# A change to a kernel

A Trainium2 kernel in raw Bass. Each change is traced through the code before it is run; then its result is given, and at the end why.

## The inputs

From the reference program:

~~~python
D_MODEL = 2048
BATCH = 1
SEQ = 256
DEPTH = 1
GRID_W = 64
NA_HEADS = 8
NA_HEAD_DIM = 128
NA_WIDTH = NA_HEADS * NA_HEAD_DIM
NA_MAX_ROWS = 8
NA_COLS = 16
S5_GROUP = 16
S5_GROUPS = 64
S5_WIDTH = S5_GROUP * S5_GROUPS
S5_STATE = 64
D_FF = 256 * (-(-8 * D_MODEL // (3 * 256)))
IN_COLS = 3 * NA_WIDTH + S5_WIDTH + 2 * D_MODEL
LN_EPS = 1e-5
DEEPNORM_ALPHA = (2.0 * DEPTH) ** 0.25
DEEPNORM_BETA = (8.0 * DEPTH) ** -0.25
kernel_name = "hybrid_natten_s5_gated_deepnorm"
_drawn_inputs = setup_inputs
def setup_inputs(seed: int = 0) -> dict:
    key = jax.random.key(seed)
    ks = jax.random.split(key, 32)
    f32 = jnp.float32
    L = DEPTH
    nrm = lambda k, shape, sc: jax.random.normal(k, shape, f32) * sc
    n = jnp.arange(S5_STATE, dtype=f32)
    return {
        "x": nrm(ks[0], (BATCH, SEQ, D_MODEL), 1.0),
        "w_in": nrm(ks[1], (L, D_MODEL, IN_COLS), D_MODEL ** -0.5),
        "b_gate": nrm(ks[2], (L, 2 * D_MODEL), 0.02),
        "na_rpb": nrm(ks[3], (L, NA_HEADS, 2 * NA_MAX_ROWS - 1, 2 * NA_COLS - 1), 0.1),
        "w_na_out": nrm(ks[4], (L, NA_WIDTH, D_MODEL), NA_WIDTH ** -0.5),
        "s5_a_re": -0.5 + nrm(ks[5], (L, 2, S5_GROUPS, S5_STATE), 0.01),
        "s5_a_im": math.pi * n + nrm(ks[6], (L, 2, S5_GROUPS, S5_STATE), 0.01),
        "s5_log_dt": jax.random.uniform(ks[7], (L, 2, S5_GROUPS), f32, math.log(1e-3), math.log(1e-1)),
        "s5_b_re": nrm(ks[8], (L, 2, S5_GROUPS, S5_STATE, S5_GROUP), (2 * S5_GROUP) ** -0.5),
        "s5_b_im": nrm(ks[9], (L, 2, S5_GROUPS, S5_STATE, S5_GROUP), (2 * S5_GROUP) ** -0.5),
        "s5_c_re": nrm(ks[10], (L, 2, S5_GROUPS, S5_GROUP, S5_STATE), (2 * S5_STATE) ** -0.5),
        "s5_c_im": nrm(ks[11], (L, 2, S5_GROUPS, S5_GROUP, S5_STATE), (2 * S5_STATE) ** -0.5),
        "s5_d": nrm(ks[12], (L, S5_GROUPS, S5_GROUP), 1.0),
        "w_glu": nrm(ks[13], (L, S5_WIDTH, S5_WIDTH), S5_WIDTH ** -0.5),
        "b_glu": nrm(ks[14], (L, S5_WIDTH), 0.02),
        "w_s5_out": nrm(ks[15], (L, S5_WIDTH, D_MODEL), S5_WIDTH ** -0.5),
        "w_out": nrm(ks[16], (L, D_MODEL, D_MODEL), DEEPNORM_BETA * D_MODEL ** -0.5),
        "ln1_g": 1.0 + nrm(ks[17], (L, D_MODEL), 0.02),
        "ln1_b": nrm(ks[18], (L, D_MODEL), 0.02),
        "w_ffn_gate": nrm(ks[19], (L, D_MODEL, D_FF), D_MODEL ** -0.5),
        "w_ffn_up": nrm(ks[20], (L, D_MODEL, D_FF), D_MODEL ** -0.5),
        "w_ffn_down": nrm(ks[21], (L, D_FF, D_MODEL), DEEPNORM_BETA * D_FF ** -0.5),
        "ln2_g": 1.0 + nrm(ks[22], (L, D_MODEL), 0.02),
        "ln2_b": nrm(ks[23], (L, D_MODEL), 0.02),
    }
def setup_inputs(seed=0):
    import zlib
    import numpy as np
    out = dict(_drawn_inputs(seed))
    spreads = {}
    factors = {'b_gate': 52.792,
     'na_rpb': 8.0,
     's5_a_re': 64.0,
     's5_a_im': 60.592,
     's5_log_dt': 62.0,
     's5_b_re': 64.0,
     's5_b_im': 64.0,
     's5_c_re': 64.0,
     's5_c_im': 64.0,
     'b_glu': 56.612,
     'ln1_g': 2.712,
     'ln1_b': 2.726,
     'ln2_g': 8.015,
     'ln2_b': 8.153}
    for name, (base, spread) in spreads.items():
        noise = np.random.default_rng([zlib.crc32(name.encode()), seed]).standard_normal(out[name].shape)
        drawn = base * np.exp(spread * noise) if base else spread * noise
        out[name] = __import__('jax').numpy.asarray(drawn.astype(out[name].dtype))
    for name, factor in factors.items():
        out[name] = (out[name] * factor).astype(out[name].dtype)
    return out
~~~

## The kernel

This version passes the check below. Parts that the changes do not touch are left out, as marked.

~~~python
from contextlib import ExitStack
import numpy as np
import concourse.bass as bass
from concourse import mybir
F32 = mybir.dt.float32
F32R = mybir.dt.float32r
I32 = mybir.dt.int32
ALU = mybir.AluOpType
ACT = mybir.ActivationFunctionType
AX = mybir.AxisListType
P = 128
T = 256
TT = T // P
D = 2048
KD = D // P
HEADS = 8
DH = 128
GRID_W = 64
ROWS = T // GRID_W
NA_ROWS = 8
WIN = 16
# ... lines 22 to 27 left out
DFF = 5632
KF = DFF // P
# ... lines 30 to 36 left out
HC = 1024
RAW = 4
SPL = 3
PER_F = 12
TILES = 8
Q = 4
NB = T // Q
# ... lines 44 to 46 left out
BAND, SHIFT = 160, 96
TOK = np.arange(T).reshape(ROWS, GRID_W).T.reshape(-1)
# ... lines 49 to 55 left out
H_WO = H_S5O + KD
H_FF = H_WO + 4 * (KD // 2)
H_DN = H_FF + 4 * KF
H_END = H_DN + 4 * (KF // 2)
# ... lines 60 to 62 left out
N_WO = N_S5O + KD
N_FF = N_WO + 8
N_DN = N_FF + 2 * KF
U_ORDER = [(0, 0), (1, 0), (2, 0), (0, 1), (1, 1), (2, 1)] + [(n, h) for n in range(3, KS) for h in range(2)]
FF_ORDER = [(0, 0), (1, 0), (2, 0), (3, 0), (0, 1), (1, 1), (2, 1), (3, 1), (4, 0), (4, 1), (5, 0), (5, 1)]
LN2_DVE, LN2_POOL = [0, 1, 2, 4, 5, 6], [3, 7]
LN2_BANKS = (0, 1, 2, 3, 6, 7)
U_EVAC = [i + LAG for i, (_, h) in enumerate(U_ORDER) if h == 1]
EXP_C = [1 / 2, 1 / 6, 1 / 24, 1 / 120, 1 / 720, 1 / 5040]
SIN_C = [-1 / 6, 1 / 120, -1 / 5040, 1 / 362880, -1 / 39916800, 1 / 6227020800]
COS_C = [-1 / 2, 1 / 24, -1 / 720, 1 / 40320, -1 / 3628800, 1 / 479001600]
# ... lines 74 to 79 stand in the diff
    with ctx:
        B0 = (nc.sbuf_base + 63) // 32 * 32
        def at(name, shape, dt, kb):
            return nc.alloc_sbuf_tensor_at(name, shape, dt, offset=B0 + int(kb * 1024))
        def sem(name):
            return ctx.enter_context(nc.semaphore(name))
        raw = at("raw", [P, RAW, HC], F32, 0)
        whi = at("whi", [P, SPL, HC], F32R, 16)
        wlo = at("wlo", [P, SPL, HC], F32R, 28)
        act16 = at("act16", [P, KD, 2, T], F32R, 40)
        ident = at("ident", [P, P], F32, 72)
        col = at("col", [P, 80], F32, 72.75)
        stats = at("stats", [P, TT, 4, 6], F32, 73.125)
        lnm = at("lnm", [P, TT, 8], F32, 73.375)
# ... lines 94 to 99 left out
        vout = at("vout", [P, TT, 512], F32, 122)
# ... lines 101 to 124 left out
        vcur = at("vcur", [P, 2, TT, DH], F32, 206.25)
        qk = at("qk", [P, 2, 2, T], F32, 208.25)
        bm = at("bm", [P, 2, TT, BAND], F32, 212.25)
        S = at("S", [P, TT, T + SHIFT], F32, 214.75)
        PT = at("PT", [P, TT, BAND], F32, 217.5)
        sm = at("sm", [P, 4, TT], F32, 220.25)
        act8b = at("act8b", [P, KS, 2, T], F32R, 130)
        mid = at("mid", [P, KF, 2, T], F32R, 74)
        hp = at("hp", [P, TT, D], F32, 162)
        lnrow = at("lnrow", [P, 2, D], F32, 178)
# ... lines 135 to 140 stand in the diff
        usum = at("usum", [P, 2, T], F32, 204)
        ps = [ctx.enter_context(nc.psum_tensor(f"bank{i}", [P, 512], F32)) for i in range(8)]
        VB, YB, AB, WB = 3, 5, 6, 7
        u_dram = nc.dram_tensor("u_dram", [P, KS, T], F32, kind="Internal").ap()
        lam_dram = nc.dram_tensor("lam_dram", [Q - 1, 2 * KS, 2, 4, 2 * NS], F32, kind="Internal").ap()
# ... lines 146 to 148 left out
        hi_ready, lo_ready, w_used = sem("hi_ready"), sem("lo_ready"), sem("w_used")
        uv_copied, loop_copied, res_added = sem("uv_copied"), sem("loop_copied"), sem("res_added")
# ... lines 151 to 182 left out
        stat_ready, sqrt_loaded, var_ready, sd_ready, ln_step, norm_ready = (
            sem(n) for n in ("stat_ready", "sqrt_loaded", "var_ready", "sd_ready", "ln_step", "norm_ready"))
        hT_odd, norm_second = sem("hT_odd"), sem("norm_second")
        hT_psum, hT_f32, hT_hi, hT_lo, h_step = (sem(n) for n in ("hT_psum", "hT_f32", "hT_hi", "hT_lo", "h_step"))
# ... lines 187 to 196 left out
        def bank_of(n):
            if n < N_V:
                return n
            if n < N_LOOP:
                return (0, 1, 2, 5)[n - N_V]
            if n < N_NA1:
                return n % 3
            if n < N_WO:
                return (0, 1, 2, 3, 4, 7)[(n - N_NA1) % 6]
            if n < N_FF:
                return (5, 6, 4, 7, 0, 1, 2, 3)[n - N_WO]
            if n < N_DN:
                return (n - N_FF) % 6
            return (6 + n - N_DN) % 8
        def bank_before(n):
            return next((o for o in range(n - 1, -1, -1) if bank_of(o) == bank_of(n)), None)
        def taken(n):
# ... lines 214 to 217 left out
            if n < N_WO:
                return x_summed, n - N_NA1 + 1
            if n < N_FF:
                return res_added, n - N_WO + 1
            if n < N_DN:
                return (g_silu, mid_ready)[(n - N_FF) % 2], (n - N_FF) // 2 + 1
            return res_added, 8 + n - N_DN + 1
        def in_blocks(v):
            return v.rearrange("p (j r b) -> p j r b", j=Q, r=ROWS)
        def from_tokens(v):
            return v.rearrange("p (b j r) -> p j r b", j=Q, r=ROWS)
        def in_tokens(v):
# ... lines 230 to 235 stand in the diff
            return (ga if o < 4 else gs)[:, 2 * f + o % 2, :]
        @block.sync
        def _(sp):
            def load(m, c):
                if not (isinstance(m, int) and 12 * m + c < RAW):
# ... lines 241 to 254 left out
            def stage_bias(f):
                sp.dma_start(bm[:, f % 2, :, :], bias[f, :, :].rearrange("p (t n) -> p t n", t=TT)
# ... lines 257 to 275 left out
            sp.dma_start(col[:, :], cols).then_inc(col_landed, 16)
# ... lines 277 to 314 left out
            for c in range(H_NA1, H_S5O + KD):
                if c == H_S5O:
                    sp.wait_ge(ys_lo, 2)
                if c in (H_S5O, H_S5O + 2, H_S5O + 4, H_S5O + 6):
                    b = slice(256 * (c - H_S5O), 256 * (c - H_S5O) + 512)
                    sp.dma_start(hp[:, :, b], xtok[:, b].rearrange("(t p) n -> p t n", p=P)).then_inc(xtok_landed, 16)
                if c in (H_S5O + 8, H_S5O + 11):
                    n = (c - H_S5O - 8) // 3
                    sp.dma_start(lnrow[:, n, :], lnrows[n:n + 1, :].to_broadcast([P, D])).then_inc(ln1_landed, 16)
# ... lines 324 to 327 left out
            c0 = H_FF + 4
# ... lines 329 to 332 left out
            sp.dma_start(lnrow[:, 0, :], lnrows[2:3, :].to_broadcast([P, D])).then_inc(ln2_landed, 16)
            sp.dma_start(lnrow[:, 1, 1536:D], lnrows[3:4, 1536:D].to_broadcast([P, 512])).then_inc(ln2_landed, 16)
# ... lines 335 to 340 left out
            for n, i in enumerate(LN2_DVE):
                sp.wait_ge(ln2_dve, n + 1)
                t, b = i // 4, slice(i % 4 * 512, i % 4 * 512 + (256 if i == LN2_DVE[5] else 512))
                sp.dma_start(out[t * P:(t + 1) * P, b], hp[:, t, b]).then_inc(stored, 16)
            t, b = LN2_DVE[5] // 4, slice(LN2_DVE[5] % 4 * 512 + 256, LN2_DVE[5] % 4 * 512 + 512)
            sp.wait_ge(ln2_dve, 7)
            sp.dma_start(out[t * P:(t + 1) * P, b], hp[:, t, b]).then_inc(stored, 16)
# ... lines 348 to 350 left out
        def _(pool):
            pool.memset(ident[:, :], 0.0).then_inc(const_step, 1)
# ... lines 353 to 360 left out
            pool.memset(lnm[:, :, 7:8], 1.0).then_inc(ones_ready, 1)
# ... lines 362 to 423 left out
            pool.wait_ge(hT_psum, 8)
# ... lines 425 to 440 left out
        def _(act):
            def split_hi(m, c):
                act.wait_ge(raw_landed[c % RAW], 48 * m + 16 * (c // RAW + 1))
                if not (isinstance(m, int) and 12 * m + c < SPL):
                    act.wait_ge(w_used, 12 * m + (c - SPL + 1))
                act.activation(whi[:, c % SPL, :], raw[:, c % RAW, :], ACT.Copy).then_inc(hi_ready, 1)
# ... lines 447 to 450 left out
            def turn_sign(f):
                act.wait_ge(bs_staged, 16 * f + 16)
                act.activation(bs[:, 1, :, :], bs[:, 1, :, :], ACT.Copy, scale=-1.0).then_inc(bs_turned, 1)
            def keep_lam():
                act.wait_ge(lam_turned, 1)
                v = ps[WB][:, :].rearrange("p (a r n) -> p a r n", a=2, r=2)
                for r in range(2):
                    act.activation(lamT[:, :, :, r, :], v[:, :, r, :].rearrange("p a (g n) -> p a g n", g=2), ACT.Copy,
                                   scale=(1.0, -1.0)[r]).then_inc(lam_kept, 1)
# ... lines 460 to 470 left out
            def decay_row(f):
# ... lines 472 to 476 left out
                act.activation(rr[:, :, 1:NB], r4[:, TILES * f:TILES * f + TILES].rearrange("p (t o) -> p t o", o=1)
                               .to_broadcast([P, TILES, NB - 1]), ACT.Copy).then_inc(r_ready, 1)
            def mirror(f):
                h = NB // 2
                act.wait_ge(tab_ready, 2 * f + 2)
                act.activation(ef[:, 0, :, 0:h], ef[:, 0, :, NB - 1:h - 1:-1], ACT.Copy).then_inc(e_mirror, 1)
                act.activation(ef[:, 2, :, 0:h], ef[:, 2, :, NB - 1:h - 1:-1], ACT.Copy, scale=-1.0).then_inc(e_mirror, 1)
                act.wait_ge(e_mirror, 2 * f + 2)
                act.activation(ef[:, 1::2, :, :].rearrange("p e t n -> p e (t n)"),
                               ef[:, 2:3, :, :].rearrange("p e t n -> p e (t n)").to_broadcast([P, 2, TILES * NB]), ACT.Copy,
                               scale=-1.0).then_inc(e_ready, 1)
            def keep_lags(f):
# ... lines 489 to 491 left out
                act.activation(lags[:, :, :].rearrange("p m n -> p (m n)"), ps[WB][:, 0:224], ACT.Copy).then_inc(w_evac, 1)
# ... lines 493 to 496 left out
            def cross_in(t, c):
                act.wait_ge(w_used, c + 1)
                act.activation(in_blocks(u[:, t, :]), from_tokens(ps[bank_of(N_U + t)][:, T:2 * T]), ACT.Copy).then_inc(in_cross, 1)
            act.dma_start(scratch[:, 0:3, :], params).then_inc(par_landed, 16)
            for i in range(XP):
                act.wait_ge(x_landed[i], 16)
                act.activation(act16[:, 2 * i:2 * i + 2, 0, :], xraw[:, 2 * i:2 * i + 2, :], ACT.Copy).then_inc(x_hi, 1)
                if i < 2:
                    act.wait_ge(raw_landed[0] if i else half_landed, 16)
                    act.activation(whi[:, 0, 512 * i:512 * i + 512], raw[:, 0, 512 * i:512 * i + 512], ACT.Copy
                                   ).then_inc(hi_ready if i else half_hi, 1)
# ... lines 508 to 535 left out
            def softmax_norm(f):
                act.wait_ge(sum_inv, f + 1)
                for t in range(TT):
                    act.activation(S[:, t, 0:BAND], S[:, t, 0:BAND], ACT.Copy, scale=sm[:, 3, t:t + 1]).then_inc(p_ready, 1)
# ... lines 540 to 544 left out
            def pt_copy(f):
# ... lines 546 to 548 left out
                act.activation(PT[:, :, :], ps[AB][:, :].rearrange("p (t n) -> p t n", t=TT)[:, :, 0:BAND], ACT.Copy).then_inc(pt_ready, 1)
            def attn_hi(f):
                act.wait_ge(pv_done, f + 1)
                act.activation(act8a[:, f, 0, :], ps[AB][:, 0:T], ACT.Copy).then_inc(att_hi, 1)
            def loop_copy(f, o):
                act.wait_ge(w_used, PER_F * f + (H_LOOP + 2 * o + 2))
                if o < 2 and f >= 2:
                    act.wait_ge(sc_ready, f - 1)
                act.activation(loop_home(f, o), ps[bank_of(N_LOOP + o)][:, T:2 * T], ACT.Copy).then_inc(loop_cross, 1)
            for f in range(HEADS):
                for j in range(PER_F):
# ... lines 560 to 569 left out
                    if f == 0:
                        if j == 0:
                            mirror(0)
                        if j == 1:
                            act.wait_ge(w_used, H_V + 16)
                            act.wait_ge(v_stored[0], 16)
                            for t in range(TT):
                                act.activation(vout[:, t, :], ps[bank_of(N_V + 2 + t)][:, :], ACT.Copy).then_inc(uv_copied, 1)
# ... lines 578 to 602 left out
            def cross(n, used):
                act.wait_ge(w_used, used)
# ... lines 605 to 614 left out
                act.activation(xsum[:, k % 4, :], ps[bank_of(n)][:, T:2 * T], ACT.Copy).then_inc(x_cross, 1)
            act.wait_ge(col_landed, 16)
            for j in range(8):
# ... lines 618 to 628 left out
                if j in (2, 3):
                    b = j - 2
                    act.wait_ge(gelu_done, b + 1)
                    act.activation(act8b[:, 4 * b:4 * b + 4, 0, :], u[:, 4 * b:4 * b + 4, :], ACT.Copy).then_inc(ys_hi, 1)
# ... lines 633 to 636 left out
                if j >= 4:
                    for t in (2 * j - 8, 2 * j - 7):
                        g = ga[:, t, :]
                        act.activation(g, g, ACT.Sigmoid, bias=col[:, t:t + 1]).then_inc(ga_sig, 1)
# ... lines 641 to 646 left out
            def glu_split(t):
                act.wait_ge(glu_y, t + 1)
                act.activation(in_tokens(act8b[:, t, 0, :]), from_blocks(u[:, t, :]), ACT.Copy).then_inc(glu_hi, 1)
            def mix_split(t):
                act.wait_ge(mix_ready, t + 1)
                act.activation(act16[:, t, 0, :], ga[:, t, :], ACT.Copy).then_inc(mix_hi, 1)
            for j in range(8):
                split_hi(0, H_GLU + j)
                t = 8 + j
                act.activation(ga[:, t, :], ga[:, t, :], ACT.Sigmoid, bias=col[:, t:t + 1]).then_inc(ga_sig, 1)
# ... lines 657 to 662 left out
            for j in range(8):
# ... lines 664 to 670 left out
                if j == 3:
                    act.wait_ge(w_used, H_NA2)
# ... lines 673 to 675 left out
                for t in (2 * j, 2 * j + 1):
                    act.activation(gs[:, t, :], gs[:, t, :], ACT.Sigmoid, bias=col[:, 16 + t:17 + t]).then_inc(gs_sig, 1)
            for j in range(KD):
                split_hi(0, H_S5O + j)
# ... lines 680 to 682 left out
            for j in range(32):
                split_hi(0, H_WO + j)
                if j < LAG_P:
                    cross(N_WO - LAG_P + j, H_WO - LAG_P + j + 1)
                if j < LAG_P + 1:
                    mix_split(KD - LAG_P - 1 + j)
            def load_sqrt(e):
                if e > 0:
                    act.wait_ge(sqrt_loaded, e)
                act.activation(lnm[:, 0, 5:6], eps1[:, :], ACT.Sqrt).then_inc(sqrt_loaded, 1)
            def mid_split_hi(n, b):
                act.wait_ge(mid_ready, n + 1)
                act.activation(mid[:, bass.ds(n, 1), 0, :], ev2[:, b:b + 1, :], ACT.Copy).then_inc(mid_hi, 1)
            def cross_gate(m, i, b, c):
                act.wait_ge(w_used, 12 * m + (H_FF + c + 1))
                act.activation(gsum[:, b, :], ps[bank_of(N_FF + 2 * i)][:, T:2 * T], ACT.Copy).then_inc(g_cross, 1)
            def cross_up(n, i, b, used):
                act.wait_ge(w_used, used)
                if not isinstance(n, int) or n >= 2:
                    act.wait_ge(mid_ready, n - 1)
                act.activation(usum[:, b, :], ps[bank_of(N_FF + (2 * i + 1) % 6)][:, T:2 * T], ACT.Copy).then_inc(u_cross, 1)
            def gate(n, i, b):
                act.wait_ge(g_summed, n + 1)
                if not isinstance(n, int) or n >= 3:
                    act.wait_ge(mid_ready, n - 2)
                act.activation(ev[:, i, :], gsum[:, b, :], ACT.Silu).then_inc(g_silu, 1)
# ... lines 709 to 737 stand in the diff
                    cross_gate(0, 0, 0, 4)
                if c == 7:
                    gate(0, 0, 0)
                    cross_up(0, 0, 0, H_FF + 6)
                if c == 8:
                    mid_split_hi(0, 0)
                    cross_gate(0, 1, 1, 6)
                if c == 9:
                    gate(1, 1, 1)
                    cross_up(1, 1, 1, H_FF + 8)
# ... lines 748 to 751 left out
            def ff(m, p, count=3):
                for i in range(count):
                    for q in range(4):
                        split_hi(m, H_FF + 4 * i + q)
                        if q == 0:
                            gate(3 * m + i - 1, (i - 1) % 3, (p + i + 1) % 2)
                        if q == 1:
                            cross_up(3 * m + i - 1, (i - 1) % 3, (p + i + 1) % 2, 12 * m + (H_FF + 4 * i))
# ... lines 760 to 764 left out
            with act.Fori(1, KF // 6) as m:
                ff(2 * m, 0)
                ff(2 * m + 1, 1)
            ff(KF // 3, 0, KF % 3)
# ... lines 769 to 780 left out
            act.wait_ge(ln_step, 4)
            root(1, 0)
            for t in range(TT):
# ... lines 784 to 786 left out
                act.activation(mrow[0:2, t, :], ps[4][0:2, t * P:(t + 1) * P], ACT.Copy).then_inc(mrow_ready, 1)
                act.wait_ge(ln_step, 6 + 2 * t)
                v = hp[:, t, 1536:D]
                act.activation(v, v, ACT.Identity, scale=lnm[:, t, 2:3], bias=lnm[:, t, 6:7]).then_inc(ln2_norm, 1)
                if t == 0:
                    root(1, 1)
            for n, i in enumerate(LN2_POOL):
                t, b = i // 4, slice(i % 4 * 512, i % 4 * 512 + 512)
                act.wait_ge(ln2_pool, n + 1)
                act.dma_start(out[t * P:(t + 1) * P, b], hp[:, t, b]).then_inc(pool_stored, 16)
        @block.vector
        def _(dve):
            def split_lo(m, c):
                dve.wait_ge(hi_ready, 12 * m + (c + 1))
                dve.tensor_tensor(wlo[:, c % SPL, :], raw[:, c % RAW, :], whi[:, c % SPL, :].bitcast(F32), ALU.subtract
                                  ).then_inc(lo_ready, 1)
            def low(o, full, hi, s):
                dve.tensor_tensor(o, full, hi.bitcast(F32), ALU.subtract).then_inc(s, 1)
# ... lines 805 to 929 left out
            def form_b(f, part):
                br, bi = (bt[:, i:i + 1, :, :].to_broadcast([P, 2, TILES, NS]) for i in range(2))
                rows = lrow[:, :, :, :, :].rearrange("p d q r n -> p r (d q) n")
                first = pt[:, :, :].rearrange("p (r a) n -> p r (a n)", r=2)
                w = wb[:, :, :, :].rearrange("p r t n -> p r (t n)")
                if part == 0:
# ... lines 936 to 941 left out
                    dve.tensor_tensor(pt[:, :, :].rearrange("p (r a) (b n) -> p r (a b) n", r=2, n=NS), br, rows, ALU.mult).then_inc(bp_prod, 1)
                    dve.tensor_tensor(tmp[:, :, 0:512].rearrange("p r (t n) -> p r t n", n=NS), bi, rows[:, ::-1, :, :], ALU.mult).then_inc(bp_prod, 1)
# ... lines 944 to 949 left out
            def table(f):
                rows = base[:, TILES * f:TILES * f + TILES, :]
# ... lines 952 to 998 left out
            for i in range(XP):
                dve.wait_ge(x_hi, i + 1)
                low(act16[:, 2 * i:2 * i + 2, 1, :], xraw[:, 2 * i:2 * i + 2, :], act16[:, 2 * i:2 * i + 2, 0, :], x_lo)
                if i < 2:
                    b = slice(512 * i, 512 * i + 512)
                    dve.wait_ge(hi_ready if i else half_hi, 1)
# ... lines 1005 to 1007 left out
            for j in range(3, H_V + LAG):
                split_lo(0, j)
                if j in U_EVAC:
                    t = U_EVAC.index(j)
                    dve.wait_ge(in_cross, t + 1)
                    dve.tensor_tensor(in_blocks(u[:, t, :]), from_tokens(ps[bank_of(N_U + t)][:, 0:T]), in_blocks(u[:, t, :]), ALU.add).then_inc(uv_copied, 1)
                parameters(j)
            for j in range(LAG, 16):
# ... lines 1016 to 1023 left out
                if j == 8 + LAG:
                    dve.wait_ge(w_used, H_V + 8)
                    for t in range(TT):
                        dve.tensor_copy(vout[:, t, :], ps[bank_of(N_V + t)][:, :]).then_inc(uv_copied, 1)
# ... lines 1028 to 1079 left out
            def loop_add(f, o):
                v = loop_home(f, o)
                dve.wait_ge(loop_cross, 6 * f + o + 1)
                dve.tensor_tensor(v, ps[bank_of(N_LOOP + o)][:, 0:T], v, ALU.add).then_inc(loop_copied, 1)
# ... lines 1084 to 1113 left out
            def add_cross(n):
                k = n - N_NA1
                dve.wait_ge(x_cross, k + 1)
                dve.tensor_tensor(xsum[:, k % 4, :], ps[bank_of(n)][:, 0:T], xsum[:, k % 4, :], ALU.add).then_inc(x_summed, 1)
# ... lines 1118 to 1185 left out
            def add_residual(n, h, t, b):
                if b == 3 and t == 0:
                    dve.wait_ge(first_row, 1 if n < N_DN else 2)
                else:
                    dve.wait_ge(w_used, h + 1)
                v = hp[:, t, b * 512:(b + 1) * 512]
                dve.scalar_tensor_tensor(out=v, in0=v, scalar=ALPHA, in1=ps[bank_of(n)][:, :], op0=ALU.mult, op1=ALU.add
                                         ).then_inc(res_added, 1)
            def block_stats(n, t, b):
                dve.wait_ge(*taken(n))
                dve.bn_stats(stats[:, t, b, :], hp[:, t, b * 512:(b + 1) * 512]).then_inc(stat_ready, 1)
            def times_gain(t, b):
                v = hp[:, t, b * 512:(b + 1) * 512]
                dve.wait_ge(stat_ready, 8 + 2 * b + t + 1)
                dve.tensor_tensor(v, v, lnrow[:, 0, b * 512:(b + 1) * 512], ALU.mult).then_inc(ln2_gain, 1)
            def variance(ln, t):
                dve.wait_ge(stat_ready, 8 * ln + 7 + t)
                dve.bn_aggr(lnm[:, t, 0:2], stats[:, t, :, :].rearrange("p a b -> p (a b)")).then_inc(var_ready, 1)
            def scale_shift(ln, t):
                o = 6 if ln else 3
                dve.wait_ge(sd_ready, 2 * ln + t + 1)
                dve.reciprocal(lnm[:, t, 2:3], lnm[:, t, 4:5]).then_inc(ln_step, 1)
                dve.wait_ge(ln_step, 4 * ln + 2 * t + 1)
                dve.scalar_tensor_tensor(out=lnm[:, t, o:o + 1], in0=lnm[:, t, 0:1], scalar=-1.0, in1=lnm[:, t, 2:3],
                                         op0=ALU.mult, op1=ALU.mult).then_inc(ln_step, 1)
            for j in range(32):
                split_lo(0, H_WO + j)
# ... lines 1213 to 1218 left out
                if j % 8 == 1 and j > 8:
                    for t in range(TT):
                        b = j // 8 - 1
                        residual(N_WO + 2 * b + t, H_WO + 8 * b + 7, t, b)
            def normalise(b, rows):
# ... lines 1224 to 1258 stand in the diff
                        split_lo(m, H_FF + 4 * i + q)
                        if q == 1:
                            up(3 * m + i - 1, (i - 1) % 3, (p + i + 1) % 2)
                        if q == 3:
                            gate_sum(3 * m + i, i, (p + i) % 2)
                            mid_low(3 * m + i - 1, (i - 1) % 3)
            def gate_sum(n, i, b):
                dve.wait_ge(g_cross, n + 1)
                dve.tensor_tensor(gsum[:, b, :], ps[bank_of(N_FF + 2 * i)][:, 0:T], gsum[:, b, :], ALU.add
                                  ).then_inc(g_summed, 1)
            def up(n, i, b):
                dve.wait_ge(u_cross, n + 1)
                dve.tensor_tensor(usum[:, b, :], ps[bank_of(N_FF + (2 * i + 1) % 6)][:, 0:T], usum[:, b, :], ALU.add
# ... lines 1272 to 1275 left out
            def mid_low(n, r):
                dve.wait_ge(mid_hi, n + 1)
                low(mid[:, bass.ds(n, 1), 1, :], ev2[:, r:r + 1, :], mid[:, bass.ds(n, 1), 0, :], mid_lo)
            for c in range(4, 12):
                split_lo(0, H_FF + c)
# ... lines 1281 to 1297 left out
            def dn_evac(b):
                for t in range(TT):
                    residual(N_DN + 2 * b + t, H_DN + 22 * b + 21, t, b)
            for c in range(4 * (KF // 2)):
                split_lo(0, H_DN + c)
                if c == 1:
                    up(KF - 1, (KF - 1) % 3, (KF - 1) % 2)
                if c == 3:
                    mid_low(KF - 1, (KF - 1) % 3)
# ... lines 1307 to 1313 left out
            residual(N_DN + 6, H_DN + 87, 0, 3)
            variance(1, 0)
            scale_shift(1, 0)
            residual(N_DN + 7, H_DN + 87, 1, 3)
            variance(1, 1)
            for n, i in enumerate(LN2_DVE):
                t, b = i // 4, slice(i % 4 * 512, i % 4 * 512 + 512)
# ... lines 1321 to 1324 left out
                for h in range(2 if n == 5 else 1):
                    w = 256 if n == 5 else 512
                    v = hp[:, t, b.start + h * w:b.start + (h + 1) * w]
                    dve.scalar_tensor_tensor(out=v, in0=v, scalar=lnm[:, t, 2:3], in1=ps[LN2_BANKS[n]][:, h * w:(h + 1) * w],
                                             op0=ALU.mult, op1=ALU.add).then_inc(ln2_dve, 1)
        @block.tensor
# ... lines 1331 to 1343 stand in the diff
                mm.then_inc(w_used, 1)
            def prod_b(c, act, k0, banks, start, stop):
                s = c % SPL
                for n in range(2 * TT):
                    t, i = n % 2, n // 2
                    hi, lo = (w[:, s, i * 512:(i + 1) * 512] for w in (whi, wlo))
                    a = act[:, k0 + i, 0, t * P:(t + 1) * P]
                    b = act[:, k0 + i, 1, t * P:(t + 1) * P]
                    pe.matmul(banks[t][:, :], a, hi, start=start and i == 0, stop=False)
# ... lines 1353 to 1359 stand in the diff
                        s = c % SPL
# ... lines 1361 to 1366 stand in the diff
                            pe.matmul(banks[t][:, :], a, hi, start=False, stop=False)
                            pe.matmul(banks[t][:, :], a, lo, start=False, stop=False)
# ... lines 1369 to 1376 stand in the diff
                o = bank_before(n)
                if o is not None:
                    pe.wait_ge(*taken(o))
            def x_split(kt):
                if kt % 2 == 0:
                    pe.wait_ge(x_lo, kt // 2 + 1)
                if kt == 4:
                    wait_split(0, 0)
            def keep_busy(bank, count):
                for i in range(count):
                    pe.matmul(bank[:, 0:T], S[:, 0, 0:P], S[:, 0, 0:T], start=True, stop=True)
            pe.wait_ge(warm_ready, 1)
            keep_busy(ps[7], 7)
            for j, (n, h) in enumerate(U_ORDER):
# ... lines 1391 to 1396 left out
                prod_w(0, j, act16, 8 * h, 8, ps[bank_of(N_U + n)], h == 0, h == 1,
                       x_split if n == 0 else None)
            def turn_lam():
# ... lines 1400 to 1402 left out
                for i in range(4):
                    mm = pe.transpose(ps[WB][:, i * P:(i + 1) * P],
                                      lp[:, i % 2, i // 2 * 2:i // 2 * 2 + 2, :].rearrange("p n g -> p (n g)"), ident[:, :])
                mm.then_inc(lam_turned, 1)
            def blocks(f):
# ... lines 1408 to 1413 left out
                for d in range(2):
                    for r in range(2):
                        for q in range(4):
                            c = cp[:, f % 2, r, 4 * d + q, 0:Q, :]
                            mm = pe.matmul(ps[WB][32 * q:32 * q + 32, (0 if d else 96):(128 if d else 224)], bs[:, r, 4 * d + q, :],
                                           c[:, ::-1, :] if d else c, start=d == 0 and r == 0, stop=d == 1 and r == 1,
                                           skip_group_check=True)
                mm.then_inc(w_round, 1)
            def s5_in(f):
# ... lines 1423 to 1428 left out
                for first in range(2):
                    for n in range(8):
                        q, r = n // 2, n % 2
                        o = r * 4 * NB + q * NB
                        for d in range(2):
                            g = slice(64, 128) if first != d else slice(0, 64)
                            ut = u4[g, f % 2, q, ::-1] if d else u4[g, f % 2, q, :]
                            mm = pe.matmul(ps[VB + d][g, o:o + NB], wb[g, r, 4 * d + q, :], ut, start=True, stop=True)
                            if first == 1 and n == 7:
                                mm.then_inc(v_ready, 1)
            def s5_out(f, d):
# ... lines 1440 to 1450 left out
                for j in range(Q):
                    for r in range(2):
                        for q in range(4):
                            s = sb[:, d, r, q * NB:q * NB + NB - 1]
                            lo = j * NB + (0 if d else 1)
                            mm = pe.matmul(ps[YB][32 * q:32 * q + 32, lo:lo + NB - 1],
                                           cp[:, f % 2, r, 4 * d + q, Q - j if d else j + 1, :], s[:, ::-1] if d else s,
                                           start=False, stop=d == 1 and j == Q - 1 and r == 1, skip_group_check=True)
                mm.then_inc(y_done, 1)
            def scores(f):
# ... lines 1461 to 1463 left out
                for t in range(TT):
                    mm = pe.matmul(ps[AB][:, t * BAND:(t + 1) * BAND], qk[:, f % 2, 0, t * P:(t + 1) * P],
                                   qk[:, f % 2, 1, t * SHIFT:t * SHIFT + BAND],
                                   start=True, stop=True)
                mm.then_inc(sc_ready, 1)
            def transposes(f):
# ... lines 1470 to 1474 left out
                mm = pe.transpose(ps[AB][:, BAND + P:BAND + T], flat[:, T + P:2 * T], ident[:, :])
                mm.then_inc(tr_ready, 1)
            def attend(f):
                pe.wait_ge(pt_ready, f + 1)
                pe.wait_ge(v_staged[f % 2], 16 * (f // 2) + 16)
                for b in range(TT):
                    mm = pe.matmul(ps[AB][:, SHIFT * b:SHIFT * b + BAND], vcur[:, f % 2, b, :], PT[:, b, :], start=b == 0, stop=b == TT - 1,
                                   skip_group_check=True)
                mm.then_inc(pv_done, 1)
# ... lines 1484 to 1522 left out
            def last_head(kt):
                if kt == HEADS - 1:
                    pe.wait_ge(att_lo, HEADS)
            for j in range(24):
# ... lines 1527 to 1535 left out
                prod_w(0, h, act8b if 8 <= j < 16 else act8a, 0, 8, ps[bank_of(n)], True, True,
                       last_head if j == 0 else None)
            for j in range(KD):
# ... lines 1539 to 1542 left out
                prod_w(0, H_S5O + j, act8b, 0, 8, ps[bank_of(N_S5O + j)], True, True)
            for j in range(32 - SPL):
                n = N_WO + 2 * (j // 8)
                if j % 8 == 0:
                    wait_bank(n)
                    wait_bank(n + 1)
                wait_split(0, H_WO + j)
# ... lines 1550 to 1587 stand in the diff
                        n = N_FF + 2 * i + q // 2
                        if q % 2 == 0:
                            pe.wait_ge(g_silu if q == 0 else mid_ready, 3 * m + (i - 2))
                        wait_split(m, H_FF + 4 * i + q)
                        prod_w(m, H_FF + 4 * i + q, act16, 8 * (q % 2), 8, ps[bank_of(n)], q % 2 == 0, q % 2 == 1)
            with pe.Fori(1, KF // 3) as m:
                ff(m)
            ff(KF // 3, KF % 3)
            def turn_shift(t):
                pe.wait_ge(ln_step, 6 + 2 * t)
                pe.transpose(ps[4][0:2, t * P:(t + 1) * P], lnm[:, t, 6:8], ident[:, :]).then_inc(ln2_turned, 1)
            for j in range(4 * (KF // 2) - SPL):
                b, i = divmod(j, KF // 2)
                n = N_DN + 2 * b
                if i == 0:
                    wait_bank(n)
                    wait_bank(n + 1)
                wait_split(0, H_DN + j)
# ... lines 1606 to 1612 stand in the diff
                t, b = i // 4, slice(i % 4 * 512, i % 4 * 512 + 512)
                if n == 3:
                    turn_shift(1)
                pe.wait_ge(mrow_ready, t + 1)
                pe.matmul(ps[LN2_BANKS[n]][:, :], mrow[:, t, :], lnrow[:, 1, b], start=True, stop=True).then_inc(ln2_row, 1)
def kernel(**inputs):
# ... lines 1619 to 1628 left out
    q, k, v, u, g1, g2 = np.split(w, [NW, 2 * NW, 3 * NW, 3 * NW + SW, 3 * NW + SW + D], axis=1)
# ... lines 1630 to 1633 left out
    ff = np.concatenate([kind_a(a["w_ffn_gate"][0]).reshape(KF, 2, P, HC),
                         kind_a(a["w_ffn_up"][0]).reshape(KF, 2, P, HC)], axis=1).reshape(-1, P, HC)
    ff[0:12] = ff[[2 * n + h for n, h in FF_ORDER]]
# ... lines 1637 to 1654 left out
    bias = np.full((HEADS, 2, GRID_W, TT, ROWS, GRID_W), -1e30, np.float32)
    for t in range(TT):
        for rl in range(2):
            row = NA_ROWS - 1 - (2 * t + rl)
            for qc in range(GRID_W):
                c0 = min(max(qc - WIN // 2, 0), GRID_W - WIN)
                bias[:, rl, qc, t, :, c0:c0 + WIN] = rpb[:, row:row + ROWS, c0 - qc + WIN - 1:c0 - qc + 2 * WIN - 1]
    bias = bias.transpose(0, 3, 1, 2, 4, 5).reshape(HEADS, T, T)[:, TOK][:, :, TOK]
    bias = np.stack([bias[:, t * P:(t + 1) * P, t * SHIFT:t * SHIFT + BAND] for t in range(TT)], axis=2).reshape(HEADS, P, TT * BAND)
# ... lines 1664 to 1677 left out
~~~

## The check

Each version is built for the chip and then run in the instruction-level simulator with its race detector on. The run must end, and the outputs must be finite and agree with the reference within bounds. A version can fail by a data race, a semaphore race, a deadlock, NaN or inf, wrong values, a read of memory that it has not written, or a refusal by the build. The simulator fills memory that was never written with NaN and refuses most reads of bytes that still belong to an earlier tile. The race detector takes semaphore waits and drains, with what follows from them, as order. Queue order serves between TensorE's matmuls and transposes, except in the row-tile case below; on another engine it does not order a compute instruction's write after an earlier compute instruction's read, whatever the distance. It also counts as data races, when nothing orders them, two engines on one PSUM bank and 32-partition quadrant, reads included; two matmuls from different row tiles of one tiling mode into one bank and quadrant; and two Pool instructions in which different Q7 cores both read or both write the same 16 partitions, the cores being counted from each operand's start partition. A wait on an engine's compute instruction covers its earlier compute instructions. Most reads of SBUF or PSUM bytes last written under another tensor's name are refused, padding included.

## Change 1, to the kernel above

~~~diff
--- before.py
+++ after.py
@@ -74,6 +74,7 @@
 MAGIC = 12582912.0
 LN2_HI, LN2_LO = 0.693359375, -2.12194440e-4
 TWO_PI = [6.28125, 0.0019340515136718750, 1.2556659146753e-06]
+PART_ACT, PART_DVE = (2, 6, 8, 10), (2, 2, 4, 6)
 ROWS_N = tuple((d, j, j if d else Q - 1 - j) for d in range(2) for j in range(Q) if (j if d else Q - 1 - j) > 0)
 def build(nc, wstream, xT, xtok, b_rows, b_states, c_rows, params, bias, cols, lnrows, out):
     ctx = ExitStack()
@@ -135,6 +136,7 @@
         ev = at("ev", [P, 4, T], F32, 194)
         ev2 = at("ev2", [P, 4, T], F32, 198)
         hT = at("hT", [P, 2, 2, T], F32, 202)
+        hTq = at("hTq", [P, 2, 4, P], F32, 202)
         mrow = at("mrow", [P, TT, P], F32, 206.25)
         xsum = at("xsum", [P, 4, T], F32, 202)
         gsum = at("gsum", [P, 2, T], F32, 202)
@@ -230,6 +232,10 @@
             return v.rearrange("p (b j r) -> p b j r", j=Q, r=ROWS)
         def from_blocks(v):
             return v.rearrange("p (j r b) -> p b j r", j=Q, r=ROWS)
+        def part_home(m, i):
+            if m == 1:
+                return ps[5][:, i * P:(i + 1) * P]
+            return ps[4 + i // 2 * 2 + m % 2][:, i % 2 * P:(i % 2 + 1) * P]
         def loop_home(f, o):
             if o < 2:
                 return qk[:, f % 2, o, :]
@@ -709,29 +715,52 @@
             def root(ln, t):
                 act.wait_ge(var_ready, 2 * ln + t + 1)
                 act.activation(lnm[:, t, 4:5], lnm[:, t, 1:2], ACT.Sqrt, bias=eps1[:, :]).then_inc(sd_ready, 1)
+            def normalise_last(t):
+                v = hp[:, t, 1536:D]
+                act.activation(v, v, ACT.Identity, scale=lnm[:, t, 2:3], bias=lnm[:, t, 3:4]).then_inc(norm_second, 1)
+            def gain_part(m, i):
+                k = 4 * (m % 2) + i
+                act.wait_ge(hT_psum, m + 1)
+                if m >= 2:
+                    act.wait_ge(hT_lo, m - 1)
+                act.activation(hTq[:, m % 2, i, :], part_home(m, i), ACT.Identity, scale=col[:, 40 + k:41 + k],
+                               bias=col[:, 56 + k:57 + k]).then_inc(hT_f32, 1)
+            def part_hi(m):
+                t, k0 = m // 2, 4 * (m % 2)
+                act.wait_ge(hT_f32, PART_ACT[m])
+                act.wait_ge(hT_odd, PART_DVE[m])
+                act.activation(act16[:, k0:k0 + 4, 0, t * P:(t + 1) * P], hTq[:, m % 2, :, :], ACT.Copy).then_inc(hT_hi, 1)
             act.wait_ge(const_step, 2)
             load_sqrt(0)
             root(0, 0)
             for c in range(2):
                 split_hi(0, H_FF + c)
+            for i in range(2):
+                gain_part(0, i)
+            part_hi(0)
+            for i in range(3):
+                gain_part(1, i)
             root(0, 1)
-            def normalise_second(b):
-                v = hp[:, 1, b * 512:(b + 1) * 512]
-                act.activation(v, v, ACT.Identity, scale=lnm[:, 1, 2:3], bias=lnm[:, 1, 3:4]).then_inc(norm_second, 1)
-            act.wait_ge(ln_step, 4)
-            normalise_second(1)
-            for g in range(8):
+            gain_part(1, 3)
+            part_hi(1)
+            split_hi(0, H_FF + 2)
+            for m in (2, 3):
+                for i in range(2):
+                    gain_part(m, i)
+                part_hi(m)
+            for t in range(TT):
+                normalise_last(t)
+            for g in range(4, 8):
                 t = 2 * g
                 act.wait_ge(hT_psum, g + 1)
-                if g >= 2:
-                    act.wait_ge(hT_lo, g - 1)
+                act.wait_ge(hT_lo, g - 1)
                 act.activation(hT[:, g % 2, 0, :], ps[4 + g % 2][:, 0:T], ACT.Identity, scale=col[:, 40 + t:41 + t],
                                bias=col[:, 56 + t:57 + t]).then_inc(hT_f32, 1)
-                act.wait_ge(hT_f32, g + 1)
-                act.wait_ge(hT_odd, g + 1)
+                act.wait_ge(hT_f32, PART_ACT[3] + g - 3)
+                act.wait_ge(hT_odd, PART_DVE[3] + g - 3)
                 act.activation(act16[:, 2 * g:2 * g + 2, 0, :], hT[:, g % 2, :, :], ACT.Copy).then_inc(hT_hi, 1)
-                if g in (3, 5):
-                    split_hi(0, H_FF + 2 + (g - 3) // 2)
+                if g == 4:
+                    split_hi(0, H_FF + 3)
             for c in range(4, 12):
                 split_hi(0, H_FF + c)
                 if c == 6:
@@ -1224,35 +1253,57 @@
                 for t in rows:
                     v = hp[:, t, b * 512:(b + 1) * 512]
                     dve.tensor_scalar(v, v, lnm[:, t, 2:3], lnm[:, t, 3:4], ALU.mult, ALU.add).then_inc(norm_ready, 1)
+            def gain_part(m, i):
+                k = 4 * (m % 2) + i
+                dve.wait_ge(hT_psum, m + 1)
+                if m >= 2:
+                    dve.wait_ge(hT_lo, m - 1)
+                dve.tensor_scalar(hTq[:, m % 2, i, :], part_home(m, i), col[:, 40 + k:41 + k], col[:, 56 + k:57 + k],
+                                  ALU.mult, ALU.add).then_inc(hT_odd, 1)
+            def part_low(m):
+                t, k0 = m // 2, 4 * (m % 2)
+                dve.wait_ge(hT_hi, m + 1)
+                low(act16[:, k0:k0 + 4, 1, t * P:(t + 1) * P], hTq[:, m % 2, :, :], act16[:, k0:k0 + 4, 0, t * P:(t + 1) * P], hT_lo)
             def gain_odd(g):
                 t = 2 * g + 1
                 dve.wait_ge(hT_psum, g + 1)
-                if g > 1:
-                    dve.wait_ge(hT_lo, g - 1)
+                dve.wait_ge(hT_lo, g - 1)
                 dve.tensor_scalar(hT[:, g % 2, 1, :], ps[6 + g % 2][:, 0:T], col[:, 40 + t:41 + t], col[:, 56 + t:57 + t],
                                   ALU.mult, ALU.add).then_inc(hT_odd, 1)
+            def pair_low(g):
+                dve.wait_ge(hT_hi, g + 1)
+                low(act16[:, 2 * g:2 * g + 2, 1, :], hT[:, g % 2, :, :], act16[:, 2 * g:2 * g + 2, 0, :], hT_lo)
             residual(N_WO + 6, H_WO + 31, 0, 3)
             variance(0, 0)
             scale_shift(0, 0)
             dve.wait_ge(ln_step, 2)
             normalise(0, [0])
-            split_lo(0, H_FF)
+            normalise(1, [0])
+            for i in (2, 3):
+                gain_part(0, i)
             residual(N_WO + 7, H_WO + 31, 1, 3)
             variance(0, 1)
-            normalise(1, [0])
+            part_low(0)
             scale_shift(0, 1)
             dve.wait_ge(ln_step, 4)
             normalise(0, [1])
-            gain_odd(0)
-            for g in range(8):
-                if g < 7:
-                    gain_odd(g + 1)
-                dve.wait_ge(hT_hi, g + 1)
-                low(act16[:, 2 * g:2 * g + 2, 1, :], hT[:, g % 2, :, :], act16[:, 2 * g:2 * g + 2, 0, :], hT_lo)
-                if g < 2:
-                    normalise(2 + g, range(TT))
-                if g in (3, 4, 6):
-                    split_lo(0, H_FF + 1 + (g - 2) // 2)
+            normalise(1, [1])
+            part_low(1)
+            for i in (2, 3):
+                gain_part(2, i)
+            part_low(2)
+            for i in (2, 3):
+                gain_part(3, i)
+            split_lo(0, H_FF)
+            part_low(3)
+            split_lo(0, H_FF + 1)
+            normalise(2, range(TT))
+            split_lo(0, H_FF + 2)
+            for g in range(4, 8):
+                gain_odd(g)
+                pair_low(g)
+                if g == 5:
+                    split_lo(0, H_FF + 3)
             def ff(m, p, count=3):
                 for i in range(count):
                     for q in range(4):
@@ -1331,13 +1382,14 @@
         def _(pe):
             def wait_split(m, c):
                 pe.wait_ge(lo_ready, 12 * m + (c + 1))
-            def prod_w(m, c, act, k0, kn, bank, start, stop, ready=None):
+            def prod_w(m, c, act, k0, kn, bank, start, stop, ready=None, parts=False):
                 s = c % SPL
                 for i in range(kn):
                     if ready:
                         ready(k0 + i)
                     both = act[:, k0 + i, :, :].rearrange("p h n -> p (h n)")
-                    pe.matmul(bank[:, :], whi[:, s, i * P:(i + 1) * P], both, start=start and i == 0, stop=stop and i == kn - 1)
+                    pe.matmul(bank[:, :], whi[:, s, i * P:(i + 1) * P], both, start=start and i == 0, stop=stop and i == kn - 1,
+                              skip_group_check=parts)
                 for i in range(kn):
                     mm = pe.matmul(bank[:, 0:T], wlo[:, s, i * P:(i + 1) * P], act[:, k0 + i, 0, :], start=False,
                                    stop=stop and i == kn - 1, skip_group_check=True)
@@ -1353,7 +1405,7 @@
                     pe.matmul(banks[t][:, :], a, lo, start=False, stop=False)
                     mm = pe.matmul(banks[t][:, :], b, hi, start=False, stop=stop and i == 1)
                 mm.then_inc(w_used, 1)
-            def prod_b_rows(c0, act, k0, banks, between=None):
+            def prod_b_rows(c0, act, k0, banks, between):
                 for t in range(TT):
                     for m in range(SPL):
                         c = c0 + m
@@ -1361,6 +1413,8 @@
                         if t == 0:
                             wait_split(0, c)
                         for i in range(2):
+                            if t == 1 and 2 * m + i in between:
+                                between[2 * m + i]()
                             hi, lo = (w[:, s, i * 512:(i + 1) * 512] for w in (whi, wlo))
                             a = act[:, k0 + 2 * m + i, 0, t * P:(t + 1) * P]
                             b = act[:, k0 + 2 * m + i, 1, t * P:(t + 1) * P]
@@ -1369,8 +1423,6 @@
                             mm = pe.matmul(banks[t][:, :], b, hi, start=False, stop=m == SPL - 1 and i == 1)
                         if t == 1:
                             mm.then_inc(w_used, 1)
-                            if between and m == SPL - 2:
-                                between()
                     if t == 0:
                         mm.then_inc(first_row, 1)
             def wait_bank(n):
@@ -1550,38 +1602,77 @@
                 if j < 8:
                     pe.wait_ge(mix_lo, 2 * j + 2)
                 prod_b(H_WO + j, act16, 2 * (j % 8), [ps[bank_of(n)], ps[bank_of(n + 1)]], j % 8 == 0, j % 8 == 7)
-            prod_b_rows(H_WO + 32 - SPL, act16, 16 - 2 * SPL, [ps[bank_of(N_WO + 6)], ps[bank_of(N_WO + 7)]])
-            def h_rows(g):
-                pe.wait_ge(norm_ready, (3, 3, 5, 7)[g // 2])
-                if g >= 2:
-                    pe.wait_ge(norm_second, 1)
-                if g < 2:
-                    pe.wait_ge(res_added, 8)
+            def h_part(m):
+                t, k0 = m // 2, 4 * (m % 2)
+                pe.wait_ge(norm_ready, m + 1)
+                if m == 0:
+                    pe.wait_ge(res_added, 4)
+                if m >= 2:
+                    pe.wait_ge(hT_f32, PART_ACT[m - 2])
+                    pe.wait_ge(hT_odd, PART_DVE[m - 2])
+                for i in range(4):
+                    mm = pe.transpose(part_home(m, i), hp[:, t, (k0 + i) * P:(k0 + i + 1) * P], ident[:, :])
+                mm.then_inc(hT_psum, 1)
+            def h_pair(g):
+                if g < 6:
+                    pe.wait_ge(norm_ready, 6)
+                    pe.wait_ge(hT_f32, PART_ACT[g - 2])
+                    pe.wait_ge(hT_odd, PART_DVE[g - 2])
                 else:
-                    pe.wait_ge(hT_f32, g - 1)
-                    pe.wait_ge(hT_odd, g - 1)
+                    pe.wait_ge(norm_second, TT)
+                    pe.wait_ge(hT_f32, PART_ACT[3] + g - 5)
+                    pe.wait_ge(hT_odd, PART_DVE[3] + g - 5)
                 for e in range(2):
                     for t in range(TT):
                         mm = pe.transpose(ps[4 + 2 * e + g % 2][:, t * P:(t + 1) * P],
                                           hp[:, t, (2 * g + e) * P:(2 * g + e + 1) * P], ident[:, :])
                 mm.then_inc(hT_psum, 1)
-            def h_split(kt):
-                if kt % 2 == 0:
-                    if 2 <= kt < 8:
-                        h_rows(2 + kt // 2)
-                    pe.wait_ge(hT_lo, kt // 2 + 1)
-            pe.wait_ge(res_added, 6)
-            keep_busy(ps[0], 9)
-            for g in range(3):
-                h_rows(g)
-            for c, (o, h) in enumerate(FF_ORDER):
+            def hi_part(c, m):
+                t, k0 = m // 2, 4 * (m % 2)
+                rows = slice(t * P, (t + 1) * P)
+                o = ps[bank_of(N_FF + c)][:, :].rearrange("p (h n) -> p h n", h=2)[:, :, rows]
+                pe.wait_ge(hi_ready, H_FF + c + 1)
+                pe.wait_ge(hT_lo, m + 1)
+                for k in range(k0, k0 + 4):
+                    pe.matmul(o, whi[:, (H_FF + c) % SPL, k * P:(k + 1) * P], act16[:, k, :, rows], start=t == 0 and k == 0,
+                              stop=False, skip_group_check=True)
+            def low_part(c):
+                wait_split(0, H_FF + c)
+                for k in range(8):
+                    mm = pe.matmul(ps[bank_of(N_FF + c)][:, 0:T], wlo[:, (H_FF + c) % SPL, k * P:(k + 1) * P], act16[:, k, 0, :],
+                                   start=False, stop=False, skip_group_check=True)
+                mm.then_inc(w_used, 1)
+            def next_pair(k):
+                if k == 4:
+                    h_pair(7)
+            def h_split(k):
+                if k % 2 == 0:
+                    pe.wait_ge(hT_lo, k // 2 + 1)
+            prod_b_rows(H_WO + 32 - SPL, act16, 16 - 2 * SPL, [ps[bank_of(N_WO + 6)], ps[bank_of(N_WO + 7)]], {5: lambda: h_part(0)})
+            h_part(1)
+            pe.wait_ge(res_added, 7)
+            keep_busy(ps[0], 3)
+            for c in range(2):
+                hi_part(c, 0)
+            h_part(2)
+            h_part(3)
+            for c in range(2):
+                hi_part(c, 1)
+            for m in range(2):
+                hi_part(2, m)
+            for m in (2, 3):
+                for c in range(3):
+                    hi_part(c, m)
+            for c in range(3):
+                low_part(c)
+                h_pair(4 + c)
+            for c in range(3, len(FF_ORDER)):
+                o, h = FF_ORDER[c]
                 if h == 0:
                     wait_bank(N_FF + o)
                 wait_split(0, H_FF + c)
                 prod_w(0, H_FF + c, act16, 8 * h, 8, ps[bank_of(N_FF + o)], h == 0, h == 1,
-                       h_split if o == 0 else None)
-                if c < 2:
-                    h_rows(6 + c)
+                       next_pair if c == 3 else h_split if (o, h) == (0, 1) else None, o < 3)
             def ff(m, count=3):
                 for i in range(count):
                     for q in range(4):
@@ -1606,7 +1697,7 @@
                 if b == 0:
                     pe.wait_ge(mid_lo, 2 * i + 2)
                 prod_b(H_DN + j, mid, 2 * i, [ps[bank_of(n)], ps[bank_of(n + 1)]], i == 0, i == KF // 2 - 1)
-            prod_b_rows(H_END - SPL, mid, KF - 2 * SPL, [ps[bank_of(N_DN + 6)], ps[bank_of(N_DN + 7)]], lambda: turn_shift(0))
+            prod_b_rows(H_END - SPL, mid, KF - 2 * SPL, [ps[bank_of(N_DN + 6)], ps[bank_of(N_DN + 7)]], {4: lambda: turn_shift(0)})
             pe.wait_ge(ones_ready, 1)
             pe.wait_ge(ln2_landed, 48)
             for n, i in enumerate(LN2_DVE):
~~~

### Trace

**1. Hunks.**
- `PART_ACT = (2, 6, 8, 10)`, `PART_DVE = (2, 2, 4, 6)`: cumulative counts of `hT_f32` and `hT_odd`.
- `hTq` [P,2,4,P] at 202 KiB: 4096 bytes, the same bytes as `hT`, `xsum`, and `gsum`/`usum`.
- `part_home(m, i)`: places in PSUM banks 4 to 7.
- ACT: `gain_part`, `part_hi`, `normalise_last` (block 3); the `hT` loop now runs g = 4..7.
- DVE: `gain_part`, `part_low`, `pair_low`; new order; block 3 no longer normalised here.
- PE: `parts` flag; `between` as a dictionary; `h_part`, `h_pair`, `hi_part`, `low_part`; banks 0 to 2.
- `turn_shift(0)` moves to key 4.

**2. Homes.** m=0: i=0,1 in `ps[4]`, i=2,3 in `ps[6]`. m=1: all in `ps[5]`. m=2: banks 4 and 6. m=3: banks 5 and 7. ACT reads i=0,1 and DVE i=2,3, except m=1, where ACT reads all four. ACT and DVE never share a bank for one m. The `N_WO` groups use banks 5,6,4,7,0,1,2,3.

**3. Counts.** `hT_f32`: 2, 6, 8, 10 after m=0..3, then 11..14 for g=4..7; the wait `PART_ACT[3] + g - 3` is 11 at g=4. `hT_odd`: 2, 2, 4, 6, then 7..10; the wait is 7 at g=4. `hT_psum`, `hT_hi`, `hT_lo` reach m+1, then g+1. `norm_ready`: (b0,t0)=1, (b1,t0)=2, (b0,t1)=3, (b1,t1)=4, (b2)=5,6. `h_part(m)` needs t=m//2, block m%2, which is count m+1. `h_pair(4)` and `h_pair(5)` read block 2 behind count 6; `h_pair(6)` and `h_pair(7)` read block 3 behind `norm_second` 2. All agree.

**4. Do the transposes overwrite a bank still read?** `h_part(0)` writes banks 4 and 6 behind `res_added` 4, which covers groups 0..3. `h_part(1)` writes bank 5 later in the PE queue, behind the same wait. `h_part(2)` waits `hT_f32` 2 and `hT_odd` 2, the readers of m=0. `h_part(3)` waits `hT_f32` 6, the readers of bank 5; bank 7 was freed at `res_added` 4. `h_pair(4)` waits 8 and 4, `h_pair(5)` 10 and 6, `h_pair(6)` 11 and 7, `h_pair(7)` 12 and 8. Each matches the last reader of its banks.

**5. Banks 0 to 2.** `pe.wait_ge(res_added, 7)` covers groups 4, 5, 6 (banks 0, 1, 2). Bank 3 is taken at c=3 by `wait_bank(N_FF + 3)`, which waits `res_added` 8. In `hi_part`, `start` is set only at t=0, k=0. The Trainium skill, "PSUM — Partial Sum Buffer", states that this clears the bits of the whole bank, and later matmuls overwrite where the bit is clear. So the t=1 columns overwrite at k=0 (m=2) and add afterwards. `keep_busy(ps[0], 3)` comes before that start. The output view [P,2,128] against the moving [P,2,128] gives 256 columns inside one bank. Whether the builder accepts the strided output is not shown by the printed lines.

**6. Is `act16` overwritten while PE still reads it?** `part_hi(0)` writes k 0..3, t=0, after `h_part(0)` completes. That follows every `prod_b` in the PE queue. The remaining matmuls of `prod_b_rows` read k=15 only (`10 + 2*2 + 1`). The g≥4 writes follow `h_pair(g)`, later still. `hi_part(c, m)` waits `hT_lo` m+1, and `low_part` follows m=3. This closes.

**7. Is there a cycle?** `h_part(0)` needs `norm_ready` 1. That needs `first_row`, given at the end of t=0, and `root(0, 0)`, which stands before ACT's `split_hi(0, H_FF + c)`. Those wait `w_used` ≥ H_FF−2 and H_FF−1, given at m=0 and m=1 of t=1, before key 5. `split_hi(0, H_FF + 2)` needs H_FF, given at the end of `prod_b_rows`. `root(0, 1)` needs `variance(0, 1)`, after DVE's `gain_part(0, i)`, which needs only `hT_psum` 1. `part_low(1)` needs `part_hi(1)`, after `root(0, 1)`. `split_hi(0, H_FF + 3)` needs `low_part(0)`, which needs `split_lo(0, H_FF)`, placed before `part_low(3)`. `h_pair(7)` sits in c=3, after `split_lo(0, H_FF + 3)` following `pair_low(5)`. No cycle appears.

**8. `normalise_last` lost `act.wait_ge(ln_step, 4)`.** Is `lnm[:, t, 2:4]` ready? `gain_part(2, i)` waits `hT_psum` 3; `h_part(2)` waited `norm_ready` 3; that instruction stood behind `ln_step` 4. The chain closes it. Its write of `hp` block 3 must follow `bn_stats`: `variance` waits `stat_ready` 7+t, and `root` waits `var_ready` on ACT.

**9. Neighbours on ACT.** `root(0, 1)` writes `lnm[:, 1, 4:5]`, which only `scale_shift(0, 1)` reads, behind `sd_ready` 2. `part_hi` waits on `hT_f32` for its own engine's writes. For m≥2, does ACT's write of slot m%2 follow its own earlier read? `hT_lo` m−1 follows `hT_hi` m−1. On DVE the same wait covers the read by `part_low(m-2)`.

**10. `hTq` against `hT`.** Slot s of either name is bytes 2048·s to 2048·(s+1). At g=4 both engines wait `hT_lo` 3, which is `part_low(2)`, the last reader of slot 0. At g=5 they wait 4. Each slot is fully written under the name that reads it: four pieces for `hTq`, two halves for `hT`.

**11. `hTq` against `xsum`.** The first ACT write follows `hT_psum` 1. PE had waited `mix_lo` up to 16 before, which follows the mixing; the lines that read `xsum`, `add_cross` apart, are left out. The old `hT` write had the same kind of chain through a later PE instruction, and `mix_lo` is in both.

**12. `gsum` and `usum` against `hT`.** `cross_gate(0, 0, 0, 4)` waits `w_used` H_FF+5, after `h_split` waited `hT_lo` 5..8 for k=8..15. All `hT` reads are done by then.

**13. Weight slots.** `hi_part` waits `hi_ready` only and reads `whi`; `low_part` waits `lo_ready`. `w_used` rises once per c, at the end of `low_part(c)`, after every read of that slot. The total is unchanged.

**14. Pool.** `pool.wait_ge(hT_psum, 8)` still marks the last transpose, `h_pair(7)`, which followed `norm_ready` 6 and `norm_second` 2. The lines after it are left out.

**15. Bank conflicts late in the stretch.** DVE's residual reads bank 3 while ACT reads bank 5. `hi_part` writes banks 0 to 2 while readers use 4 to 7. At c=8 and c=10, `wait_bank` for banks 4 and 5 waits only on `res_added`; the ACT reads at g=6, 7 are covered by `hT_lo` 8 at c=4.

**16. `turn_shift(0)`.** Key 4 is m=2, i=0 at t=1, right after the m=1 increment: the same place as before.

**17. Semaphore races.** `hT_f32` and `norm_second` rise on ACT only, `hT_odd`, `hT_lo`, `norm_ready` on DVE only, `hT_psum` on PE only. No wait can be met by different increments.

**18. Weighing.** Every count agrees and every bank reuse has a closing wait. The riskiest new access is the partial accumulation in `hi_part`, closed by `start=t == 0 and k == 0` and `pe.wait_ge(res_added, 7)`. Next is `normalise_last`, closed through `pe.wait_ge(norm_ready, m + 1)`. The left-out lines and the strided PSUM output remain open. The version is expected to pass.

Verdict before the run: it passes the check (chance of passing: 77 in 100).

### Result

The version passed the check. It also gave the right result on a Trainium2 chip.

## Why change 1 passed

A near version failed with a data race:

~~~text
PsumBankConflict: PSUM bank conflict (core 0): Activation READ(bank4) and the earlier DVE READ(bank4) both use PSUM bank 4, partitions 0-31, and nothing orders them: the earlier instruction is DVE instruction #801 and engine Activation is only synchronized with DVE instructions through #798.
[cut]
~~~

From that version to this one (the hunks that bear on the fault; 3 others are left out):

~~~diff
--- before.py
+++ after.py
@@ -233,4 +233,8 @@
         def from_blocks(v):
             return v.rearrange("p (j r b) -> p b j r", j=Q, r=ROWS)
+        def part_home(m, i):
+            if m == 1:
+                return ps[5][:, i * P:(i + 1) * P]
+            return ps[4 + i // 2 * 2 + m % 2][:, i % 2 * P:(i % 2 + 1) * P]
         def loop_home(f, o):
             if o < 2:
@@ -720,5 +724,5 @@
                 if m >= 2:
                     act.wait_ge(hT_lo, m - 1)
-                act.activation(hTq[:, m % 2, i, :], ps[4 + m][:, i * P:(i + 1) * P], ACT.Identity, scale=col[:, 40 + k:41 + k],
+                act.activation(hTq[:, m % 2, i, :], part_home(m, i), ACT.Identity, scale=col[:, 40 + k:41 + k],
                                bias=col[:, 56 + k:57 + k]).then_inc(hT_f32, 1)
             def part_hi(m):
@@ -1255,5 +1259,5 @@
                 if m >= 2:
                     dve.wait_ge(hT_lo, m - 1)
-                dve.tensor_scalar(hTq[:, m % 2, i, :], ps[4 + m][:, i * P:(i + 1) * P], col[:, 40 + k:41 + k], col[:, 56 + k:57 + k],
+                dve.tensor_scalar(hTq[:, m % 2, i, :], part_home(m, i), col[:, 40 + k:41 + k], col[:, 56 + k:57 + k],
                                   ALU.mult, ALU.add).then_inc(hT_odd, 1)
             def part_low(m):
@@ -1603,6 +1608,9 @@
                 if m == 0:
                     pe.wait_ge(res_added, 4)
+                if m >= 2:
+                    pe.wait_ge(hT_f32, PART_ACT[m - 2])
+                    pe.wait_ge(hT_odd, PART_DVE[m - 2])
                 for i in range(4):
-                    mm = pe.transpose(ps[4 + m][:, i * P:(i + 1) * P], hp[:, t, (k0 + i) * P:(k0 + i + 1) * P], ident[:, :])
+                    mm = pe.transpose(part_home(m, i), hp[:, t, (k0 + i) * P:(k0 + i + 1) * P], ident[:, :])
                 mm.then_inc(hT_psum, 1)
             def h_pair(g):
~~~

The place most exposed is the new split of the parts m=0, 2, 3 between two engines. Both `gain_part` functions wait on `hT_psum` m+1 (for m ≥ 2 also on `hT_lo` m−1, which belongs to an earlier part) and then read PSUM, with no wait on each other's reads of the same part: ACT takes i=0,1 and DVE takes i=2,3 at m=0, 2, 3.

In the near version both read `ps[4 + m][:, i * P:(i + 1) * P]`, one bank at different columns. The message names an Activation read and a DVE read of bank 4; that is likely m=0, the part whose home was `ps[4 + m]` = bank 4. The rule comes from the Trainium skill, "PSUM — Partial Sum Buffer": two engines on one bank and quadrant collide, read against read and at disjoint columns too. The message agrees with it.

`part_home` keeps them apart: `ps[4 + i // 2 * 2 + m % 2]` gives ACT banks 4, 4, 5 and DVE banks 6, 6, 7 at m=0, 2, 3. At m=1 all four pieces lie in `ps[5]`, and ACT alone reads them.

Banks are now reused, so `h_part` waits `PART_ACT[m - 2]` and `PART_DVE[m - 2]` for m ≥ 2: `hT_f32` 2 and `hT_odd` 2 before banks 4 and 6 are rewritten, `hT_f32` 6 before bank 5. The near version had no such waits, but there each part had its own bank; a version with `part_home` and without the waits is not shown.

The trace in hindsight. Step 2 decided it: "ACT and DVE never share a bank for one m"; step 4 closed the reuse of banks 4 to 7.

Step 17's closing "No wait can be met by different increments" holds for its six semaphores in the printed lines; that no other line raises them rested on left-out lines. Steps 11 and 14 did too, and step 11 leaned on the old write's chain.

Step 15's "covered by `hT_lo` 8 at c=4" holds: there `h_split` waits `hT_lo` 5, 6, 7 and 8 at k=8, 10, 12 and 14.

The result settles step 5's doubt: the strided output of `hi_part` builds and gives right values, on the chip too.

To carry over. When a change divides the evacuation of PSUM between ScalarE and VectorE behind one shared wait, list the bank each engine reads on every trip: different columns of one bank and quadrant still collide, reads included. If the banks are then reused, check that the next TensorE write waits on the counts of both readers, or on a count that follows both.
